# A change to a kernel

A Trainium2 kernel in Tile. Each change is traced through the code before it is run; then its result is given, and at the end why.

## The inputs

From the reference program:

~~~python
D_MODEL = 1024
BATCH = 1
SEQ = 1024
DEPTH = 1
DEC_BATCH = 1
DEC_SEQ = 64
PAST_LEN = 512
CHUNK = 64
N_HEADS_A = 16
N_KV_A = 4
HEAD_DIM_A = 64
GROUP_A = N_HEADS_A // N_KV_A
WINDOW = 128
WINDOW_CHUNKS = WINDOW // CHUNK
BAND = (WINDOW_CHUNKS + 1) * CHUNK
ROT_DIM = HEAD_DIM_A // 4
ROPE_THETA = 500000.0
WIDTH_A = N_HEADS_A * HEAD_DIM_A
KV_WIDTH_A = N_KV_A * HEAD_DIM_A
N_HEADS_B = 8
HEAD_DK_B = 128
HEAD_DV_B = 128
CONV_W = 4
QK_WIDTH_B = N_HEADS_B * HEAD_DK_B
WIDTH_B = N_HEADS_B * HEAD_DV_B
CONV_CH = 2 * QK_WIDTH_B + WIDTH_B
SPLITS = (WIDTH_A, KV_WIDTH_A, KV_WIDTH_A, WIDTH_A, CONV_CH, N_HEADS_B, N_HEADS_B, WIDTH_B, D_MODEL, D_MODEL)
D_IN = sum(SPLITS)
ALPHA = (2.0 * DEPTH) ** 0.25
BETA_INIT = (8.0 * DEPTH) ** -0.25
LN_EPS = 1e-5
RMS_EPS = 1e-6
L2_EPS = 1e-6
NEG_INF = -1e30
kernel_name = "hybrid_swa_sink_gated_deltanet_stream_step"
_first_inputs = setup_inputs
_narrow_inputs = setup_inputs
~~~

The reference program's inputs, by name, type and shape:

~~~text
x_prompt: float32 [1, 1024, 1024]
x_sample: float32 [1, 64, 1024]
cache_attn_k: float32 [1, 128, 4, 64]
cache_attn_v: float32 [1, 128, 4, 64]
state_conv: float32 [1, 3, 3072]
state_delta: float32 [1, 8, 128, 128]
w_in: float32 [1024, 8720]
attn_sinks: float32 [16]
conv_w: float32 [4, 3072]
a_log: float32 [8]
dt_bias: float32 [8]
delta_norm_w: float32 [128]
w_o_attn: float32 [1024, 1024]
w_o_delta: float32 [1024, 1024]
w_out: float32 [1024, 1024]
ln_g: float32 [1024]
ln_b: float32 [1024]
~~~

## The kernel

This version passes the check below. Parts that the changes do not touch are left out, as marked.

~~~python
import itertools
from contextlib import ExitStack, contextmanager, nullcontext
import numpy as np
import concourse.bacc as bacc
import concourse.bass as bass
import concourse.tile as tile
from concourse import mybir
from concourse.bass_utils import run_bass_kernel_spmd
F32 = mybir.dt.float32
F32R = mybir.dt.float32r
I32 = mybir.dt.int32
U8 = mybir.dt.uint8
# ... lines 13 to 17 left out
D = 1024
SEQ = 1024
DEC = 64
NT = SEQ + DEC
KT = 8
PAST = 512
CH = 64
NCH = SEQ // CH + 1
NPAIR = 4
ALPHA = 2.0 ** 0.25
LN_EPS = 1e-5
RMS_EPS = 1e-6
# ... lines 30 to 37 stand in the diff
BLOCKS = (70000, 76000, 52000, 79000)
NORM = 11984
STEP = (2200, 2100, 1450)
PROD = 3672
# ... lines 42 to 48 stand in the diff
        self.nc, self.tc, self.I, self.O = nc, tc, I, O
        self.n = 0
        self.order = EARLY
        self.hp = 0
        self.wn = 0
# ... lines 54 to 57 left out
    def urgent(self):
        tc = self.tc
        p = tc.cur_priority
        tc.cur_priority = self.hp
        yield
        self.hp = tc.cur_priority
        tc.cur_priority = p
    def t(self, pool, shape, tag, dt=F32, bufs=None):
        kw = {} if bufs is None else {"bufs": bufs}
        return pool.tile(shape, dt, tag=tag, name=self.nm(tag), **kw)
    def ps(self, shape=(128, 512)):
        return self.bgp.tile([128, 512], F32, tag="bg", name=self.nm("bg"), bufs=5)
    def pjt(self):
        return self.pjp.tile([128, 512], F32, tag="pj", name=self.nm("pj"), bufs=3)
    def split(self, hi, lo, raw):
        self.nc.scalar.activation(hi, raw, AF.Copy)
        self.nc.vector.tensor_tensor(lo, raw, hi.bitcast(F32), ALU.subtract)
    def rsqrt(self, out, a, tag, w):
# ... lines 76 to 78 left out
        m = out.shape[0]
        ti, tf = ti[:m], tf[:m]
        nc.vector.tensor_scalar(ti, a.bitcast(I32), 1, None, ALU.logical_shift_right)
        nc.vector.tensor_scalar(out.bitcast(I32), ti, -1.0, float(0x5F3759DF), ALU.mult, ALU.add)
        for _ in range(3):
# ... lines 84 to 91 stand in the diff
        tc = self.tc
        need = 0
        base = tc.cur_priority
        lead, rest = base, base + 400_000
        for want in chain:
            lead = tc.cur_priority
            tc.cur_priority = rest
            need += want * scale
            while need > 0:
                n = next(fill, None)
                if n is None:
                    need = 0
                else:
                    need -= n
            rest = tc.cur_priority
            tc.cur_priority = lead
        tc.cur_priority = rest
    @staticmethod
    def drain(work):
        for _ in work:
            pass
    def weights(self, parts=1, also=None):
        nc = self.nc
        with self.urgent():
            raw = self.t(self.wp, [128, KT, 128], "wraw", bufs=2)
            hi = self.t(self.wp, [128, KT, 128], "whi", F32R, bufs=2)
            lo = self.t(self.wp, [128, KT, 128], "wlo", F32R, bufs=2)
            for i in range(parts):
                k = slice(i * KT // parts, (i + 1) * KT // parts)
                nc.sync.dma_start(raw[:, k], self.I["w_tiles"][self.wn][:, k])
# ... lines 122 to 136 left out
    def project(self, evac, edge=False, w=None, soon=False):
        hi, lo = w or self.weights()
        pss = [None] * 3
        if edge:
            for g, (a, n) in enumerate(GROUPS):
                pss[g] = self.ps() if bool(w) == EDGE else self.pjt()
            for i, kt in enumerate(self.order):
                for g, (a, n) in enumerate(GROUPS):
                    yield from self.mm3(pss[g][:, :n], hi, lo, kt, a, n, i == 0, i == KT - 1)
            with self.urgent():
                for g, (a, n) in enumerate(GROUPS):
                    evac(g, a, n, pss[g][:, :n])
        else:
            for g, (a, n) in enumerate(GROUPS):
                ps = self.pjt()
                for kt in range(KT):
                    yield from self.mm3(ps[:, :n], hi, lo, kt, a, n, kt == 0, kt == KT - 1)
                with self.urgent() if soon else nullcontext():
                    evac(g, a, n, ps[:, :n])
    def load_x(self):
        nc = self.nc
        raw = self.t(self.pl, [128, KT, NT], "pl")
        self.ring = [self.t(self.rp, [128, 2, NT], "ring", F32R) for _ in range(KT)]
        self.w0 = []
# ... lines 161 to 167 stand in the diff
            step = 1 if g == 0 else 2
            ks = range(0, KT, step)
            def also(i):
                for k in (2 * i, 2 * i + 1):
                    load(k, step, a, n, nc.sync)
            if g < 2:
                self.w0.append(self.weights(4 if g == 0 else 2, also if g == 0 else None))
            with self.urgent():
                if g > 0:
                    for k in ks:
                        load(k, step, a, n, nc.sync)
                for kt in range(KT):
                    xk = self.ring[kt]
                    self.split(xk[:, 0, a : a + n], xk[:, 1, a : a + n], raw[:, kt, a : a + n])
    def fetch(self, src, raw, order=range(KT)):
        for kt in order:
            self.nc.sync.dma_start(raw[kt], src[kt])
    def refill(self, raw, src, order):
        self.order = order
        self.fetch(src, raw, [k for k in order if k < len(raw)])
        w = self.weights()
        raw = list(raw)
# ... lines 190 to 195 left out
    def reload(self, raw):
        new = []
        for kt in self.order:
            with self.urgent():
                xk = self.t(self.rp, [128, 2, NT], "ring", F32R)
                self.split(xk[:, 0, :], xk[:, 1, :], raw[kt])
            new.append(xk)
        self.ring = [new[self.order.index(kt)] for kt in range(KT)]
    def consts(self):
        nc, I = self.nc, self.I
        cf = self.t(self.cp, [128, 2 * 128 + 2 * 64], "cf")
        nc.sync.dma_start(cf, I["cf"])
        c = lambda i: cf[:, i * 128 : (i + 1) * 128]
        self.ident, self.stru2 = c(0), c(1)
        self.later = self.t(self.cp, [128, 128], "later", F32R)
        nc.scalar.activation(self.later, self.stru2, AF.Copy)
# ... lines 212 to 218 stand in the diff
        nc.sync.dma_start(sm, I["small"])
        self.convw = sm[:, 0:96].rearrange("p (t j) -> p t j", j=4)
        self.sconv = sm[:, 96:168].rearrange("p (t j) -> p t j", j=3)
        self.alog, self.dtb, self.dnw = sm[:, 168:172], sm[:, 172:176], sm[:, 176:177]
        self.sink = sm[:, 177:185].rearrange("p (g u) -> p g u", u=2)
        self.m4, self.m16, self.m32, self.m64 = sm[:, 185:189], sm[:, 189:191], sm[:, 191:195], sm[:, 195:197]
# ... lines 225 to 247 stand in the diff
            ps = self.pjt()
            o = ps[:m, :272]
            for kt in range(KT):
                if t < 8:
                    xh, xl = (self.ring[kt][:, s, t * 128 : t * 128 + m] for s in (0, 1))
                    self.mm(o, xh, hi[:, kt], kt == 0, False)
                    self.mm(o, xl, hi[:, kt], False, False)
                    self.mm(o, xh, lo[:, kt], False, kt == KT - 1)
                else:
                    self.mm(ps[:, :272], rest[:, kt], hi[:, kt], kt == 0, False)
                    self.mm(ps[:, :272], rest[:, kt], lo[:, kt], False, kt == KT - 1)
            nc.scalar.activation(self.V[:m, t, :], ps[:m, :256], AF.Copy)
# ... lines 260 to 268 stand in the diff
        self.mm(sw[:, :144], swap, abt.rearrange("p t c -> p (t c)"))
        sw = sw[:, :144].rearrange("p (t c) -> p t c", c=16)
        gb = self.t(self.rq, [128, 18, 8], "gb")
        g4 = gb.rearrange("p (t two) c -> p t two c", two=2)
        nc.vector.tensor_copy(g4[0:64, :, 0, :], abt[0:64, :, 0:8])
        nc.vector.tensor_copy(g4[64:128, :, 0, :], sw[64:128, :, 8:16])
        nc.vector.tensor_copy(g4[0:64, :, 1, :], sw[0:64, :, 0:8])
        nc.vector.tensor_copy(g4[64:128, :, 1, :], abt[64:128, :, 8:16])
        gbr = gb.rearrange("p c k -> p k c")
        W = [128, 4, NCH]
        tt = lambda s: self.t(self.rq, W, s)
# ... lines 280 to 282 left out
        nc.scalar.activation(ex, aa, AF.Exp, scale=-1.0)
# ... lines 284 to 291 left out
        be = self.t(self.cp, W, "beta")
# ... lines 293 to 298 left out
        ps = self.ps()
        cols = 4 * NCH
        for i, m in enumerate((tri2, self.stru2, onelo, onehi)):
            self.mm(ps[:, i * cols : (i + 1) * cols], m, gf)
        dec = self.t(self.cp, [128, 4, 4, NCH], "dec")
        nc.scalar.activation(dec.rearrange("p a b c -> p (a b c)"), ps[:, : 4 * cols], AF.Exp)
        self.egc, self.kd, egl0, egl1 = (dec[:, i] for i in range(4))
# ... lines 306 to 388 stand in the diff
            dst = (self.gA, self.gB)[i // 8]
            def ev(g, a, n, ps):
                th = self.t(self.mp, [128, 384], "gt", bufs=3)
                nc.scalar.activation(th[:, :n], ps, AF.Tanh, scale=0.5)
                nc.sync.dma_start(dst[i % 8, :, a : a + n], th[:, :n])
            yield from self.project(ev)
# ... lines 395 to 418 stand in the diff
                    nc.vector.tensor_reduce(mx[:, hf, b : b + 1], ps[:, b * 192 + off : b * 192 + off + nk], AX.X, ALU.max)
            else:
                nc.vector.tensor_reduce(mx[:, hf, :nb], ps[:, : 192 * nb].rearrange("p (b k) -> p b k", k=192), AX.X, ALU.max)
        ns = self.nsink[:, 2 * gp : 2 * gp + 2, u, None].to_broadcast([128, 2, nb])
        nc.vector.scalar_tensor_tensor(nm[:, :, :nb], mx[:, :, :nb], -0.125, ns, ALU.mult, ALU.min)
        nc.vector.tensor_tensor(es[:, :, :nb], nm[:, :, :nb], ns, ALU.subtract)
        nc.scalar.activation(es[:, :, :nb], es[:, :, :nb], AF.Exp)
        P = self.t(self.at, [128, 2, 384], "P", bufs=2)
        for hf, ps in enumerate(sc):
            for b, off, k0, nk in spans:
                k = slice(b * 192 + off, b * 192 + off + nk)
# ... lines 430 to 432 left out
        for hf in range(2):
            for b, off, k0, nk in spans:
                k = slice(b * 192 + off, b * 192 + off + nk)
                nc.vector.tensor_scalar(P[:, hf, k], P[:, hf, k], sm[:, hf, b : b + 1], None, ALU.mult)
        return P
    def flip(self, cp, P):
        nc = self.nc
        PT = self.t(self.at, [128, 3, 2, 128], "PT", bufs=2)
        if cp == 0:
            parts = [(1, 128, 64), (2, 256, 128)]
        elif cp == 8:
            parts = [(0, 0, 128), (1, 128, 64)]
        else:
            parts = [(0, 0, 128), (1, 128, 128), (2, 256, 128)]
        for hf in range(2):
            ps = self.pjt() if hf else self.ps()
            for j, c0, w in parts:
                self.tr(ps[:w, j * 128 : (j + 1) * 128], P[:, hf, c0 : c0 + w])
            ev = nc.vector.tensor_copy if hf else nc.scalar.copy
            if 0 < cp < 8:
                ev(PT[:, :, hf, :], ps[:, :384].rearrange("p (j m) -> p j m", m=128))
            else:
                for j, c0, w in parts:
                    ev(PT[:w, j, hf, :], ps[:w, j * 128 : (j + 1) * 128])
        return PT
    def values(self, cp, gp, u, PT, o):
        full, lw, up = slice(0, 128), slice(0, 64), slice(64, 128)
        if cp == 8:
            terms = [[(self.cv, full, 0), (self.V[:, 8], lw, 1)]]
        elif cp == 0:
            terms = [[(self.V[:, 0], lw, 1)], [(self.V[:, 0], full, 2)]]
        else:
            terms = [
                [(self.V[:, cp - 1], full, 0), (self.V[:, cp], lw, 1)],
                [(self.V[:, cp], full, 2), (self.V[:, cp - 1], up, 1)],
            ]
        for b, tl in enumerate(terms):
            for i, (v, p, j) in enumerate(tl):
                for hf in range(2):
                    g = 2 * gp + hf
# ... lines 473 to 496 stand in the diff
            if i < len(units):
                P[units[i]] = self.scores(*units[i])
# ... lines 499 to 504 stand in the diff
                prev = [None]
                def ev(g, a, n, ps, s=s, h=h, ct=ct, prev=prev):
                    pre = self.t(self.bp, [128, 390], "pre", bufs=2)
                    if g == 0:
                        nc.gpsimd.memset(pre[:, 0:3], 0.0)
                    else:
                        nc.gpsimd.tensor_copy(pre[:, 0:3], prev[0][:, 384:387])
                    if g < 2:
                        nc.scalar.activation(pre[:, 3 : 3 + n], ps, AF.Copy)
                        w = n
                    else:
                        nc.scalar.activation(pre[:, 3:259], ps[:, :256], AF.Copy)
                        nc.gpsimd.tensor_copy(pre[:, 259:262], self.sconv[:, ct, :])
                        nc.scalar.activation(pre[:, 262:326], ps[:, 256:320], AF.Copy)
                        w = 323
                        nc.gpsimd.tensor_copy(self.ncv[:, ct, 0, :], pre[:, 256:259])
                        nc.gpsimd.tensor_copy(self.ncv[:, ct, 1, :], pre[:, 323:326])
                    acc = self.t(self.bp, [128, 384], "acc", bufs=2)
                    th = self.t(self.mp, [128, 384], "gt", bufs=3)
                    cw = lambda j: self.convw[:, ct, j : j + 1]
                    nc.scalar.activation(acc[:, :w], pre[:, 0:w], AF.Copy, scale=cw(0))
                    for j in range(1, 4):
                        nc.vector.scalar_tensor_tensor(acc[:, :w], pre[:, j : j + w], cw(j), acc[:, :w], ALU.mult, ALU.add)
                    nc.scalar.activation(th[:, :w], acc[:, :w], AF.Tanh, scale=0.5)
                    for i, m in ((0, n),) if g < 2 else ((0, 256), (259, 64)):
                        c = (a + (i and 256)) // CH
                        o = qkv[:, s, c : c + m // CH, h, :]
# ... lines 532 to 538 stand in the diff
        for h in range(2):
            def ev(g, a, n, ps):
                th = self.t(self.mp, [128, 384], "gt", bufs=3)
                nc.scalar.activation(th[:, :n], ps, AF.Tanh, scale=0.5)
                nc.vector.scalar_tensor_tensor(th[:, :n], th[:, :n], 1.0, ps, ALU.add, ALU.mult)
                nc.sync.dma_start(self.zsd[2 * p + h, :, a : a + n], th[:, :n])
            last = p == NPAIR - 1
            yield from self.project(ev, edge=last and h == 1, soon=last)
    def logs(self, p, grp):
        c0, n = grp
        S = [128, n, 64]
# ... lines 550 to 555 left out
    def decay(self, grp, gm):
        nc = self.nc
        n = grp[1]
        S = [128, n, 64]
        ps = self.ps()
# ... lines 561 to 566 left out
    def products(self, grp, qkv, d, dt):
        nc = self.nc
        c0, n = grp
        cs = slice(c0, c0 + n)
        S = [128, n, 64]
        ps = self.ps()
# ... lines 573 to 582 left out
    def blocks(self, p, d):
        nc = self.nc
        MT = d["MT"]
        W = [128, NCH]
        rk, F, nF, nk = (self.t(self.bp, W, s, bufs=2) for s in ("rk", "F", "nF", "nk"))
# ... lines 588 to 611 left out
        T = tf.rearrange("p (b i j) -> p b i j", b=2, j=16)
# ... lines 613 to 625 left out
    def prep(self, p, grp, qkv, d, e):
        nc = self.nc
        c0, n = grp
        cs = slice(c0, c0 + n)
# ... lines 630 to 635 left out
        def spread(dst, src, m, w):
            S = [128, n, m.shape[1], w]
# ... lines 638 to 650 left out
        B = [128, n, 128]
        spread(X, d["XC"][:, cs], self.m16, 16)
        spread(V, d["UC"][:, cs], self.m16, 16)
        ps = turn(k2)
# ... lines 655 to 664 left out
        ps = turn(v2)
# ... lines 666 to 680 left out
        ps = turn(q2)
# ... lines 682 to 748 left out
    def steps(self, p, qkv, d):
# ... lines 750 to 753 left out
        for gi, (c0, n) in enumerate(CGROUPS):
# ... lines 755 to 763 left out
            self.drain(side)
# ... lines 765 to 770 left out
        rq, ro = (self.t(self.bp, [128, NCH], s, bufs=2) for s in ("rq", "ro"))
# ... lines 772 to 781 left out
        for c0, n in CGROUPS:
# ... lines 783 to 810 left out
            def ev(g, a, n, ps):
                tg = self.t(self.mp, [128, 384], "gt", bufs=3)
                nc.sync.dma_start(tg[:, :n], self.gA[t, :, a : a + n])
                nc.vector.scalar_tensor_tensor(tg[:, :n], tg[:, :n], 1.0, ps, ALU.add, ALU.mult)
                nc.sync.dma_start(self.hA[t, :, a : a + n], tg[:, :n])
            yield from self.project(ev, edge=t in (0, 7), w=None if t else w)
    def out_b(self, w):
# ... lines 818 to 820 left out
        for t in range(8):
            def ev(g, a, n, ps):
                tg = self.t(self.mp, [128, 384], "gt", bufs=3)
                ha = self.t(self.fp, [128, 384], "ha", bufs=2)
                nc.sync.dma_start(ha[:, :n], self.hA[t, :, a : a + n])
                nc.sync.dma_start(tg[:, :n], self.gB[t, :, a : a + n])
                nc.vector.scalar_tensor_tensor(tg[:, :n], tg[:, :n], 1.0, ps, ALU.add, ALU.mult)
                nc.vector.tensor_tensor(self.h[:, t, a : a + n], ha[:, :n], tg[:, :n], ALU.add)
            if t:
                for kt in (t - 1,) if t < 7 else (6, 7):
                    with self.urgent():
                        raw = self.t(self.wp, [128, D], "wraw", bufs=2)
# ... lines 833 to 835 left out
    def final(self):
        nc, I = self.nc, self.I
        whi, wlo = self.wo
        new = []
        for kt in range(KT):
# ... lines 841 to 845 left out
        rest = self.rest(self.t(self.wp, [128, KT, 128], "wlo", F32R, bufs=2), new)
        lng = self.t(self.pl, [128, 2, D], "pl")
        nc.sync.dma_start(lng, I["ln"])
        for t in (0, 1, 2, 3, 8, 4, 5, 6, 7):
# ... lines 850 to 854 left out
            first, last, half = t == 0, t == 7, t == 8
            parts = ((0, 512), (512, 256), (768, 256)) if last else ((0, 512), (512, 512))
            np_ = len(parts)
            pss = [self.ps() if first else self.pjt() for _ in parts]
            order = [(kt, i) for kt in range(KT) for i in range(np_)] if first else [(kt, i) for i in range(np_) for kt in range(KT)]
            for kt, i in order:
                c0, w = parts[i]
                cs = slice(c0, c0 + w)
# ... lines 863 to 877 left out
    def rest(self, dst, ring):
        for kt in range(KT):
            self.nc.gpsimd.tensor_copy(dst[:, kt].rearrange("p (s n) -> p s n", s=2), ring[kt][:, :, NT - 64 :].bitcast(F32))
        return dst
    def layer_norm(self, t, m, r, st, lng, cuts):
# ... lines 883 to 886 left out
        keep = self.tc.keep_in_program_order if cuts > 1 else lambda i: i
        cols = [slice(i * D // cuts, (i + 1) * D // cuts) for i in range(cuts)]
# ... lines 889 to 893 left out
        work = center()
# ... lines 895 to 904 left out
        self.drain(work)
# ... lines 906 to 912 left out
    def fills(self, qkv):
        gates = iter(range(16 - sum(GATES), 16))
# ... lines 915 to 928 left out
        self.pa = [pa[:, k] for k in range(PBW // NT)]
        w = self.refill(self.pa, self.prodA, LATE)
        yield from self.out_a(w)
    def run(self):
        tc = self.tc
        with ExitStack() as es:
            pool = lambda name, **kw: es.enter_context(tc.tile_pool(name=name, bufs=1, **kw))
            self.cp = pool("cp")
            self.tiny = pool("tiny")
            self.rp = es.enter_context(tc.tile_pool(name="rp", bufs=8))
            self.wp = pool("wp")
# ... lines 940 to 962 stand in the diff
                        fill = self.fills(qkv)
                        next(fill)
                        before = iter(())
                        for p in range(NPAIR):
                            while self.ready[p] < READY[0]:
                                next(fill)
                            self.weave(self.both(before, self.ahead(p, qkv[p], D[p])), fill)
                            while self.ready[p] < READY[1]:
                                next(fill)
                            self.weave(self.steps(p, qkv[p], D[p]), fill)
                            before = self.norm(p, qkv[p], D[p])
                        self.weave(before, fill)
                        self.drain(fill)
                        w = self.refill(self.pa, self.prodB, EARLY)
                with tc.tile_pool(name="plc", bufs=2) as self.pl:
                    with tc.tile_pool(name="fp", bufs=1) as self.fp:
                        self.drain(self.out_b(w))
# ... lines 980 to 991 left out
    for gp in range(2):
# ... lines 993 to 995 left out
def tables():
# ... lines 997 to 1000 left out
    rope = np.zeros((128, 2, NT), np.float32)
# ... lines 1002 to 1009 left out
    same = (i[:, None] // 64) == (i[None, :] // 64)
# ... lines 1011 to 1020 left out
    cg = np.concatenate([swap, tri2, onelo, onehi], axis=1)
# ... lines 1022 to 1025 left out
def kernel(x_prompt, x_sample, cache_attn_k, cache_attn_v, state_conv, state_delta, w_in, attn_sinks, conv_w,
# ... lines 1027 to 1034 left out
    cols = kc + qc + [1536 + t for t in qc]
    gates = iter([6672 + 128 * t + ar for t in range(16)])
# ... lines 1037 to 1043 left out
    tiles = [lay(w[:, np.concatenate(cols)], len(cols))]
    tiles.append(lay(a(w_o_attn)[np.concatenate(qc)], 8))
    tiles.append(lay(a(w_o_delta), 8))
    ev, od = np.arange(0, 8, 2), np.arange(1, 8, 2)
    vab = np.concatenate([1280 + np.arange(256), 5632 + ev, 5640 + ev, 5632 + od, 5640 + od])
    rope, cf, cg, masks = tables()
# ... lines 1050 to 1056 left out
    ck = a(cache_attn_k)[0].reshape(128, 2, 2, 64).transpose(2, 3, 1, 0).reshape(128, 2, 128)
    ins = {
        "xT": c(x.T).reshape(KT, 128, NT),
        "x_tok": c(x),
        "w_tiles": c(np.concatenate(tiles, axis=0)),
        "w_vab": c(w[:, vab]).reshape(KT, 128, 272),
        "w_out": c(a(w_out)).reshape(KT, 128, D),
        "rope": rope,
        "cf": cf,
        "cg": cg,
        "masks": masks,
        "small": c(small),
        "cache_k": c(ck),
        "cache_v": c(a(cache_attn_v)[0].reshape(128, 256)),
# ... lines 1071 to 1077 stand in the diff
        Build(nc, tc, I, O).run()
    r = run_bass_kernel_spmd(nc, [ins], core_ids=[0]).results[0]
    y = r["o_y"]
    nk = lambda v: c(v.reshape(2, 64, 2, 128).transpose(3, 2, 0, 1)).reshape(1, 128, 4, 64)
    nv = lambda v: v.reshape(1, 128, 4, 64)
    nconv = c(r["o_nc"].transpose(2, 3, 1, 0)).reshape(2, 1, 3, 3072)
    return (y[None, :SEQ], y[None, SEQ:], nk(r["o_nkp"]), nv(r["o_nvp"]), nconv[0], r["o_nd"][0][None],
            nk(r["o_nks"]), nv(r["o_nvs"]), nconv[1], r["o_nd"][1][None])
~~~

## The check

Each version is built for the chip and then run in the instruction-level simulator with its race detector on. The run must end, and the outputs must be finite and agree with the reference within bounds. A version can fail by a data race, a semaphore race, a deadlock, NaN or inf, wrong values, a read of memory that it has not written, or a refusal by the build. The simulator fills memory that was never written with NaN and refuses most reads of bytes that still belong to an earlier tile. Tile gives a tile its slot at its first write; tiles of one tag take their slots in the order in which the code first writes them, while other ready work may be reordered; a deadlock over slots is found when the kernel is built.

## Change 1, to the kernel above

~~~diff
--- before.py
+++ after.py
@@ -30,8 +30,10 @@
 L2_EPS = 1e-6
 GROUPS = ((0, 384), (384, 384), (768, 320))
 PBW = 6 * NT
-EARLY, LATE = (0, 1, 2, 3, 4, 5, 6, 7), (2, 3, 4, 5, 6, 7, 0, 1)
+EARLY, LATE, LATER = (0, 1, 2, 3, 4, 5, 6, 7), (2, 3, 4, 5, 6, 7, 0, 1), (4, 5, 6, 7, 0, 1, 2, 3)
 KW = SEQ + 128 + DEC
+HN = NT // 4
+QUARTERS = tuple((i * HN, HN) for i in range(4))
 SWAPMASK = [i + 8 if i < 8 else i - 8 if i < 16 else i for i in range(32)]
 HS = (slice(0, 64), slice(64, 128))
 SHORT = 2310
@@ -42,7 +44,7 @@
 UNIT = 8797
 EDGE = False
 READY = (4, 6)
-GATES = (0, 1, 1, 1)
+GATES = (0, 1, 1, 0)
 CGROUPS = ((0, 4), (4, 4), (8, 4), (12, 4), (16, 1))
 class Build:
     def __init__(self, nc, tc, I, O):
@@ -84,8 +86,8 @@
             nc.vector.tensor_tensor(tf, out, out, ALU.mult)
             nc.vector.scalar_tensor_tensor(tf, tf, -0.5, a, ALU.mult, ALU.mult)
             nc.vector.scalar_tensor_tensor(out, tf, 1.5, out, ALU.add, ALU.mult)
-    def mm(self, o, l, r, start=True, stop=True):
-        self.tc.keep_in_program_order(self.nc.tensor.matmul(o, l, r, start=start, stop=stop))
+    def mm(self, o, l, r, start=True, stop=True, skip=False):
+        self.tc.keep_in_program_order(self.nc.tensor.matmul(o, l, r, start=start, stop=stop, skip_group_check=skip))
     def tr(self, o, x):
         self.tc.keep_in_program_order(self.nc.tensor.transpose(o, x, self.ident))
     def weave(self, chain, fill, scale=1.0):
@@ -161,7 +163,7 @@
         def load(k, step, a, n, q):
             q.dma_start(raw[:, k : k + step, a : a + n], self.I["xT"][k : k + step, :, a : a + n].rearrange("k p n -> p k n"))
         with self.urgent():
-            act = self.t(self.mp, [128, 384], "gt", bufs=3)
+            act = self.t(self.pl, [128, 8], "act")
             nc.gpsimd.memset(act[:, 0:1], 0.0)
             nc.scalar.activation(act[:, 0:1], act[:, 0:1], AF.Copy)
         for g, (a, n) in enumerate(GROUPS):
@@ -212,7 +214,7 @@
         c = lambda i: cf[:, 256 + i * 64 : 256 + (i + 1) * 64]
         self.cmask, self.id64 = (c(i) for i in range(2))
         self.masks = self.t(self.cp, [128, 2, 32], "masks", U8)
-        mf = self.t(self.mp, [128, 2, 32], "gt", bufs=3)
+        mf = self.t(self.pl, [128, 2, 32], "mf")
         nc.sync.dma_start(mf, I["masks"])
         nc.vector.tensor_copy(self.masks, mf)
         sm = self.t(self.cp, [128, 24 * 4 + 24 * 3 + 4 + 4 + 1 + 8 + 12], "sm")
@@ -225,23 +227,129 @@
         self.nsink = self.t(self.cp, [128, 4, 2], "nsink")
         nc.vector.tensor_scalar(self.nsink, self.sink, -1.0, None, ALU.mult)
         self.ncv = self.t(self.cp, [128, 24, 2, 3], "ncv")
+    def sums_x(self):
+        nc = self.nc
+        self.T = {}
+        late = []
+        for k in range(4):
+            xr = self.t(self.vb, [128, 2, NT], "xr", bufs=2)
+            nc.sync.dma_start(xr, self.I["xT"].rearrange("(h k) p n -> k p h n", h=2)[k])
+            xv = xr.rearrange("p k (g h n) -> p k h g n", g=2, h=2)
+            b11, b12, b21, b22 = xv[:, 0, 0], xv[:, 0, 1], xv[:, 1, 0], xv[:, 1, 1]
+            tm = {i: self.t(self.vb, [128, 2, HN], f"tm{i}", bufs=4 if i == 4 else 1) for i in (1, 2, 3, 4)}
+            for i, x, y in ((1, b12, b11), (2, b22, tm[1]), (3, b22, b12), (4, b21, tm[2])):
+                nc.gpsimd.tensor_tensor(tm[i], x, y, ALU.subtract)
+            for i in (2, 1, 3):
+                d = self.T[i, k] = self.t(self.rp2, [128, 2, 2, HN], "ring2", F32R, bufs=12)
+                self.split(d[:, 0], d[:, 1], tm[i])
+            late.append(tm[4])
+        return late
+    def place_last(self, src):
+        for k in range(4):
+            d = self.ring[k].rearrange("p s (g h n) -> p s h g n", g=2, h=2)[:, :, 1]
+            self.split(d[:, 0], d[:, 1], src[k])
+    def restore_x(self):
+        raws = []
+        for j in range(2):
+            raw = self.t(self.wp, [128, 2, 2, HN], "wraw", bufs=2)
+            for k in range(2):
+                src = self.I["xT"][2 * j + k].rearrange("p (g h n) -> p h g n", g=2, h=2)[:, 1]
+                self.nc.sync.dma_start(raw[:, k], src)
+            raws += [raw[:, 0], raw[:, 1]]
+        with self.urgent():
+            self.place_last(raws)
+    def operand(self, name, k, g):
+        if name[0] == "T" and name != "T4":
+            d = self.T[int(name[1]), k]
+            return d[:, 0, g], d[:, 1, g]
+        kt, h = {"B11": (k, 0), "T4": (k, 1), "B21": (4 + k, 0), "B22": (4 + k, 1)}[name]
+        c = slice((2 * g + h) * HN, (2 * g + h + 1) * HN)
+        return self.ring[kt][:, 0, c], self.ring[kt][:, 1, c]
+    def weights7(self):
+        nc = self.nc
+        out = []
+        with self.urgent():
+            raw = []
+            for m in range(2):
+                r = self.t(self.wp, [128, KT, 128], "wraw", bufs=2)
+                nc.sync.dma_start(r, self.I["w_tiles"][self.wn + m])
+                raw.append(r)
+            self.wn += 2
+            a11, a12, a21, a22 = (raw[m][:, 4 * k : 4 * k + 4] for m in range(2) for k in range(2))
+            S = self.t(self.ws, [128, 4, 4, 128], "sums")
+            s1, s2, s3, s4 = (S[:, i] for i in range(4))
+            sub = lambda d, x, y, op: nc.gpsimd.tensor_tensor(d, x, y, op)
+            sub(s1, a21, a22, ALU.add)
+            sub(s2, s1, a11, ALU.subtract)
+            sub(s3, a11, a21, ALU.subtract)
+            sub(s4, a12, s2, ALU.subtract)
+            for i, x in enumerate((a11, a12, s2, s1, s3, a22, s4)):
+                pool, tag, bufs = ((self.wp, "whi", 2), (self.wp, "wlo", 2), (self.ws, "wx", 3), (self.ws, "wx", 3))[self.wi % 4]
+                self.wi += 1
+                w = self.t(pool, [128, KT, 128], tag, F32R, bufs=bufs)
+                self.split(w[:, :4], w[:, 4:], x)
+                out.append((w[:, :4], w[:, 4:]))
+        return out
+    def product(self, ps, w, name, g, first, last):
+        hi, lo = w
+        for k in range(4):
+            xh, xl = self.operand(name, k, g)
+            for i, (l, r) in enumerate(((hi, xh), (hi, xl), (lo, xh))):
+                self.mm(ps[:, :HN], l[:, k], r, first and k == 0 and i == 0, last and k == 3 and i == 2, True)
+                yield HN
+    def stream(self, jobs):
+        nc = self.nc
+        tail = None
+        def keep(ps):
+            u = self.t(self.ws, [128, HN], "u", bufs=4)
+            with self.urgent():
+                nc.scalar.activation(u, ps[:, :HN], AF.Copy)
+            return u
+        for evac in jobs:
+            W = self.weights7()
+            for g in range(2):
+                cols = (2 * g * HN, (2 * g + 1) * HN)
+                A = self.pjt()
+                yield from self.product(A, W[0], "B11", g, True, False)
+                p1 = keep(A)
+                if tail:
+                    yield from tail
+                B = self.pjt()
+                yield from self.product(B, W[1], "B21", g, True, True)
+                evac(0, cols[0], B[:, :HN], p1)
+                yield from self.product(A, W[2], "T2", g, False, False)
+                u2 = keep(A)
+                C = self.pjt()
+                yield from self.product(C, W[3], "T1", g, True, False)
+                yield from self.product(A, W[4], "T3", g, False, False)
+                u3 = keep(A)
+                evac(1, cols[1], C[:, :HN], u3)
+                def rest(evac=evac, W=W, g=g, cols=cols, A=A, C=C, u2=u2):
+                    yield from self.product(A, W[5], "T4", g, False, True)
+                    evac(1, cols[0], A[:, :HN], None)
+                    yield from self.product(C, W[6], "B22", g, False, True)
+                    evac(0, cols[1], C[:, :HN], u2)
+                tail = rest()
+        yield from tail
+    def land(self, dst, ps, add):
+        with self.urgent():
+            if add is None:
+                self.nc.scalar.activation(dst, ps, AF.Copy)
+            else:
+                self.nc.vector.tensor_tensor(dst, ps, add, ALU.add)
     def vab(self):
         nc, I = self.nc, self.I
-        wt = self.t(self.pl, [128, 2, KT, 272], "pl", F32R)
+        wt = self.t(self.vb, [128, 2, KT, 272], "wt", F32R)
         hi, lo = wt[:, 0], wt[:, 1]
         for k in (0, 4):
             wr = self.t(self.wp, [128, 4, 272], "wraw", bufs=2)
             with self.urgent():
                 nc.sync.dma_start(wr, I["w_vab"][k : k + 4].rearrange("k p c -> p k c"))
                 self.split(hi[:, k : k + 4], lo[:, k : k + 4], wr)
-        cg = []
-        for i in range(2):
-            c = self.t(self.mp, [128, 256], "gt", bufs=3)
-            nc.scalar.dma_start(c, I["cg"][:, i * 256 : (i + 1) * 256])
-            cg += [c[:, :128], c[:, 128:]]
         self.V = self.t(self.ap, [128, 9, 256], "V")
-        abt = self.t(self.rq, [128, 9, 16], "abt")
+        abt = self.t(self.ap, [128, 9, 16], "abt")
         rest = self.rest(self.t(self.wp, [128, KT, 128], "whi", F32R, bufs=2), self.ring)
+        late = self.sums_x()
         nc.vector.memset(abt, 0.0)
         for t in range(9):
             m = 128 if t < 8 else 64
@@ -260,9 +368,16 @@
             nc.scalar.activation(abt[:m, t, :], ps[:m, 256:272], AF.Copy)
         for dst, c in ((self.V, slice(0, 256)), (abt, slice(256, 272))):
             nc.vector.tensor_tensor(dst[:m, 8, :], ps[64:128, c], dst[:m, 8, :], ALU.add)
-        return abt, cg
-    def gates(self, abt, cg):
-        nc = self.nc
+        with self.urgent():
+            self.place_last(late)
+        return abt
+    def gates(self, abt):
+        nc = self.nc
+        cg = []
+        for i in range(4):
+            c = self.t(self.rq, [128, 128], f"cg{i}")
+            nc.scalar.dma_start(c, self.I["cg"][:, i * 128 : (i + 1) * 128])
+            cg.append(c)
         swap, tri2, onelo, onehi = cg
         yield 24 * 384
         sw = self.ps()
@@ -306,83 +421,97 @@
         self.egl = (egl0, egl1)
         self.negc = self.t(self.cp, W, "negc")
         nc.vector.tensor_scalar(self.negc, self.egc, -1.0, None, ALU.mult)
-    def rope(self, ps, a, n):
-        nc = self.nc
-        raw, sh = (self.t(self.rq, [128, 384], s, bufs=2)[:, :n] for s in ("rraw", "rsh"))
-        nc.scalar.activation(raw, ps, AF.Copy)
+    def rope(self, raw, sh, a, n):
+        nc = self.nc
         nc.vector.stream_shuffle(sh, raw, SWAPMASK)
         nc.vector.tensor_tensor(sh, sh, self.sinT[:, a : a + n], ALU.mult)
         nc.vector.tensor_tensor(raw, raw, self.cosT[:, a : a + n], ALU.mult)
-        return raw, sh
+    def load_rope(self, pool):
+        cs = self.t(pool, [128, 2, NT], "cs")
+        self.nc.sync.dma_start(cs, self.I["rope"])
+        self.cosT, self.sinT = cs[:, 0], cs[:, 1]
     def branch_a_keys(self):
         nc, I = self.nc, self.I
-        self.kpp = kp = self.tc.tile_pool(name="kp", bufs=1)
-        self.kT = self.t(kp.__enter__(), [128, 2, KW], "kT")
-        nc.sync.dma_start(self.kT[:, :, SEQ : SEQ + 128], I["cache_k"])
         self.cv = self.t(self.ap, [128, 256], "cv")
         nc.sync.dma_start(self.cv, I["cache_v"])
-        self.rqp = rq = self.tc.tile_pool(name="rq", bufs=1)
-        self.rq = rq.__enter__()
-        cs = self.t(self.rq, [128, 2, NT], "cs")
-        nc.sync.dma_start(cs, I["rope"])
-        self.cosT, self.sinT = cs[:, 0], cs[:, 1]
+        self.load_rope(self.pl)
+        def put(gp, src, dst):
+            n = src.shape[-1]
+            for s, part in enumerate(self.key_parts(src)):
+                nc.sync.dma_start(self.k_d[s, gp][:, dst : dst + n], part.bitcast(F32))
         for g, (a, n) in enumerate(GROUPS):
             for gp in range(2):
                 ps = self.ps()[:, :n]
                 for kt in range(KT):
                     self.drain(self.mm3(ps, *self.w0[gp], kt, a, n, kt == 0, kt == KT - 1))
-                raw, sh = self.rope(ps, a, n)
+                raw, sh = (self.t(self.pl, [128, 384], x, bufs=2)[:, :n] for x in ("rraw", "rsh"))
+                nc.scalar.activation(raw, ps, AF.Copy)
+                self.rope(raw, sh, a, n)
+                nc.vector.tensor_tensor(raw, raw, sh, ALU.add)
                 w = min(n, SEQ - a)
-                for o, c in ((a, slice(0, w)), (SEQ + 128, slice(w, n))):
-                    if c.stop > c.start:
-                        nc.vector.tensor_tensor(self.kT[:, gp, o : o + c.stop - c.start], raw[:, c], sh[:, c], ALU.add)
-        nc.sync.dma_start(self.O["o_nkp"], self.kT[:, :, SEQ - 128 : SEQ])
-        nc.sync.dma_start(self.O["o_nks"], self.kT[:, :, KW - 128 : KW])
-    def spread_keys(self):
-        with self.tc.tile_pool(name="kt2", bufs=1) as pool:
-            for gp in range(2):
-                parts = [self.t(pool, [128, KW], s, F32R) for s in ("khi", "klo")]
-                self.split(*parts, self.kT[:, gp])
-                for s in range(2):
-                    self.nc.sync.dma_start(self.k_d[s, gp], parts[s].bitcast(F32))
-                yield
-        self.kpp.__exit__(None, None, None)
-        self.load_keys(self.kp, slice(0, SEQ))
-        yield
-    def load_keys(self, dst, cols):
-        for s in range(2):
-            for hf in range(2):
-                for half in HS:
-                    self.nc.sync.dma_start(dst[half, s, hf].bitcast(F32), self.k_d[s, :, HS[hf], cols].rearrange("g r x -> r g x"))
-    def branch_a_project(self, gates):
-        nc = self.nc
-        for t in range(8):
-            if t % 2 == 0:
-                q = self.t(self.pl, [128, 2, NCH, 2, CH], "pl", F32R)
-            def ev(g, a, n, ps):
-                raw, sh = self.rope(ps, a, n)
+                put(gp, raw[:, :w], a)
+                if g == 2:
+                    put(gp, raw[:, w:], SEQ + 128)
+                    nc.sync.dma_start(self.O["o_nkp"][:, gp], raw[:, w - 128 : w])
+                    nc.sync.dma_start(self.O["o_nks"][:, gp, 64:128], raw[:, w:])
+        ck = self.t(self.pl, [128, 2, 128], "ck")
+        nc.sync.dma_start(ck, I["cache_k"])
+        for gp in range(2):
+            put(gp, ck[:, gp], SEQ)
+        nc.sync.dma_start(self.O["o_nks"][:, :, 0:64], ck[:, :, 64:128])
+    def key_parts(self, src):
+        n = src.shape[-1]
+        parts = [self.t(self.pl, [128, 384], x, F32R, bufs=2)[:, :n] for x in ("khi", "klo")]
+        self.split(*parts, src)
+        return parts
+    def load_keys(self, gp, c0, n):
+        k = self.t(self.at, [128, 2, 2, 256], "keys", F32R, bufs=2)
+        for half in HS:
+            src = self.k_d[:, gp, :, c0 : c0 + n].rearrange("s (h r) x -> r s h x", h=2)
+            self.nc.sync.dma_start(k[half, :, :, :n].bitcast(F32), src)
+        return k
+    def front(self, gates):
+        nc = self.nc
+        self.done = False
+        def query(j):
+            def ev(m, a, ps, add):
+                raw, sh = (self.t(self.rq, [128, HN], x, bufs=2) for x in ("rraw", "rsh"))
+                self.land(raw, ps, add)
+                self.rope(raw, sh, a, HN)
                 nc.vector.tensor_tensor(raw, raw, sh, ALU.add)
-                self.split(*(q[:, s, a // CH : (a + n) // CH, t % 2] for s in range(2)), raw.rearrange("p (c i) -> p c i", i=CH))
-            work = self.project(ev)
-            if t == 0:
-                self.weave(gates, work)
-            self.drain(work)
-            if t % 2:
-                nc.sync.dma_start(self.qd[t // 2].rearrange("s p x -> p s x"), q.rearrange("p s c i q -> p s (c i q)").bitcast(F32))
-        self.rqp.__exit__(None, None, None)
-        self.sz = self.t(self.pl, [128, KT, NT], "pl")
-        self.kp = self.t(self.pl, [128, 2, 2, 2, SEQ], "pl", F32R)
-        keys = self.spread_keys()
-        for t in range(8):
-            def ev(g, a, n, ps):
-                th = self.t(self.mp, [128, 384], "gt", bufs=3)
-                nc.scalar.activation(th[:, :n], ps, AF.Tanh, scale=0.5)
-                nc.vector.scalar_tensor_tensor(self.sz[:, t, a : a + n], th[:, :n], 1.0, ps, ALU.add, ALU.mult)
-            self.drain(self.project(ev))
-            next(keys, None)
+                q = self.t(self.rq, [128, 2, HN], "qsp", F32R, bufs=2)
+                self.split(q[:, 0], q[:, 1], raw)
+                dst = self.qd[j].rearrange("s p (m n) -> p s m n", m=2)[:, :, m, a : a + HN]
+                nc.sync.dma_start(dst, q.bitcast(F32))
+            return ev
+        def gate(dst, t, silu):
+            def ev(m, a, ps, add):
+                src = ps
+                if add is not None:
+                    src = self.t(self.ws, [128, HN], "gs", bufs=5)
+                    self.land(src, ps, add)
+                th = self.t(self.ws, [128, HN], "gs", bufs=5)
+                nc.scalar.activation(th, src, AF.Tanh, scale=0.5)
+                if silu:
+                    nc.vector.scalar_tensor_tensor(th, th, 1.0, src, ALU.add, ALU.mult)
+                nc.sync.dma_start(dst[t + m, :, a : a + HN], th)
+            return ev
+        def jobs():
+            for j in range(4):
+                yield query(j)
+            for j in range(4):
+                yield gate(self.zA, 2 * j, True)
+            self.done = True
+            for i in range(0, 16 - sum(GATES), 2):
+                yield gate((self.gA, self.gB)[i // 8], i % 8, False)
+        work = self.stream(jobs())
+        self.weave(gates, work)
+        while not self.done:
+            next(work)
         nc.sync.dma_start(self.O["o_nvp"], self.V[:, 7, :])
         nc.sync.dma_start(self.O["o_nvs"][0:64], self.cv[64:128, :])
         nc.sync.dma_start(self.O["o_nvs"][64:128], self.V[0:64, 8, :])
+        return work
     def gate_project(self, tiles):
         nc = self.nc
         for i in tiles:
@@ -395,24 +524,27 @@
     def scores(self, cp, gp, u):
         nc = self.nc
         if cp == 8:
-            spans = [(0, 0, 0, 192)]
+            spans, window = [(0, 0, 0, 192)], (SEQ, 192)
         elif cp == 0:
-            spans = [(0, 128, 0, 64), (1, 64, 0, 128)]
+            spans, window = [(0, 128, 0, 64), (1, 64, 0, 128)], (0, 128)
         else:
-            c = 2 * cp
-            spans = [(0, 0, (c - 2) * 64, 192), (1, 0, (c - 1) * 64, 192)]
+            spans, window = [(0, 0, 0, 192), (1, 0, 64, 192)], (128 * (cp - 1), 256)
+        if u == 0:
+            self.keys = self.load_keys(gp, *window)
         nb = len(spans)
         mx, nm, es, sm = (self.t(self.at, [128, 2, 2], s, bufs=2) for s in ("mx", "nm", "es", "smm"))
-        keys = self.ks if cp == 8 else self.kp
+        keys = self.keys
         sc = [self.ps() for _ in range(2)]
-        q = self.t(self.at, [128, 2, 256], "q", F32R, bufs=3)
+        q = self.t(self.at, [128, 2, 2, 2, 64], "q", F32R, bufs=2)
         for s in range(2):
-            src = self.qd[2 * gp + u, s].rearrange("(h r) x -> r h x", h=2)
-            nc.sync.dma_start(q[HS[s], :, : 128 * nb].bitcast(F32), src[:, :, 256 * cp : 256 * cp + 128 * nb])
+            src = self.qd[2 * gp + u, s].rearrange("(h r) (m n) -> r m h n", h=2, m=2)
+            for m in range(2):
+                c = src[:, m, :, 128 * cp : 128 * cp + 64 * nb].rearrange("r h (b i) -> r h b i", i=64)
+                nc.sync.dma_start(q[HS[s], :, :nb, m].bitcast(F32), c)
         for b, off, k0, nk in spans:
             for hf in range(2):
                 for s in range(2):
-                    self.mm(sc[hf][:, b * 192 + off : b * 192 + off + nk], q[:, hf, 128 * b : 128 * b + 128], keys[:, s, hf, gp, k0 : k0 + nk], s == 0, s == 1)
+                    self.mm(sc[hf][:, b * 192 + off : b * 192 + off + nk], q[:, hf, b].rearrange("p m i -> p (m i)"), keys[:, s, hf, k0 : k0 + nk], s == 0, s == 1)
         for hf, ps in enumerate(sc):
             if cp == 0:
                 for b, off, k0, nk in spans:
@@ -473,24 +605,23 @@
                     self.mm(o[b][HS[hf], 128 * u : 128 * u + 128], v[p, g * 64 : g * 64 + 64], PT[p, j, hf], i == 0, i == len(tl) - 1)
     def attention(self):
         nc = self.nc
-        self.ks = self.t(self.at, [128, 2, 2, 2, KW - SEQ], "ks", F32R)
-        self.load_keys(self.ks, slice(SEQ, KW))
         units = [(cp, gp, u) for cp in range(9) for gp in range(2) for u in range(2)]
         P, PT, o = {}, {}, None
         for i in range(len(units) + 2):
             if i > 1:
                 cp, gp, u = unit = units[i - 2]
                 n = 1 if cp == 8 else 2
+                cols = slice(128 * cp, 128 * cp + 64 * n)
                 if u == 0:
                     o = [self.ps() for _ in range(n)]
+                    z = self.t(self.at, [128, 4, 128], "z", bufs=2)[:, :, : 64 * n]
+                    nc.sync.dma_start(z, self.zA[4 * gp : 4 * gp + 4, :, cols].rearrange("t p n -> p t n"))
                 self.values(cp, gp, u, PT.pop(unit), o)
                 if u == 1:
-                    s = self.sz[:, 4 * gp : 4 * gp + 4, 128 * cp : 128 * cp + 64 * n].rearrange("p t (b q) -> p t b q", q=64)
+                    s = z.rearrange("p t (b q) -> p t b q", q=64)
                     for b in range(n):
                         nc.vector.tensor_tensor(s[:, :, b], o[b][:, :256].rearrange("p (t q) -> p t q", q=64), s[:, :, b], ALU.mult)
-                    if gp == 1 and cp in (3, 7, 8):
-                        lo, hi = {3: (0, 512), 7: (512, 1024), 8: (1024, NT)}[cp]
-                        nc.sync.dma_start(self.prodA[:, :, lo:hi].rearrange("t p n -> p t n"), self.sz[:, :, lo:hi])
+                    nc.sync.dma_start(self.prodA[4 * gp : 4 * gp + 4, :, cols].rearrange("t p n -> p t n"), z)
             if 0 < i <= len(units):
                 unit = units[i - 1]
                 PT[unit] = self.flip(unit[0], P.pop(unit))
@@ -499,6 +630,7 @@
             yield UNIT
     def pair_project(self, p, qkv):
         nc = self.nc
+        self.order = LATER if p == 0 else EARLY
         for s in range(3):
             for h in range(2):
                 ct = 8 * s + 2 * p + h
@@ -532,7 +664,7 @@
                         v = lambda x: x[:, i : i + m].rearrange("p (c t) -> p c t", t=CH)
                         nc.vector.scalar_tensor_tensor(o, v(th), 1.0, v(acc), ALU.add, ALU.mult)
                     prev[0] = pre
-                yield from self.project(ev)
+                yield from self.project(ev, edge=p + s + h == 0)
                 self.ready[p] += 1
     def zb_project(self, p):
         nc = self.nc
@@ -940,23 +1072,31 @@
             self.pjp = pool("pjp", space=PSUM)
             self.bgp = pool("bgp", space=PSUM)
             dp = pool("dp", space=DRAM)
-            self.prodA, self.prodB, self.gA, self.gB, self.zsd, self.hA = (
-                dp.tile([8, 128, NT], F32, tag=s, name=s) for s in ("prodA", "prodB", "gA_d", "gB_d", "zs_d", "hA_d"))
+            self.prodA, self.prodB, self.gA, self.gB, self.zsd, self.hA, self.zA = (
+                dp.tile([8, 128, NT], F32, tag=s, name=s) for s in ("prodA", "prodB", "gA_d", "gB_d", "zs_d", "hA_d", "zA_d"))
             self.k_d = dp.tile([2, 2, 128, KW], F32, tag="k_d", name="k_d")
             self.qd = dp.tile([4, 2, 128, 2 * NT], F32, tag="q_d", name="q_d")
             self.hp = tc.cur_priority
             tc.cur_priority = self.hp + 1_000_000
-            with tc.tile_pool(name="mp", bufs=1) as self.mp:
-                with tc.tile_pool(name="pla", bufs=2) as self.pl:
+            self.wi = 0
+            scope = lambda name: tc.tile_pool(name=name, bufs=1)
+            with scope("ap") as self.ap:
+                with scope("pla") as self.pl:
                     self.load_x()
                     self.consts()
-                    with tc.tile_pool(name="ap", bufs=1) as self.ap:
-                        self.branch_a_keys()
-                        self.branch_a_project(self.gates(*self.vab()))
-                        gates = self.gate_project(range(16 - sum(GATES)))
-                        with tc.tile_pool(name="at", bufs=1) as self.at:
-                            self.weave(self.attention(), gates)
-                        self.drain(gates)
+                    self.branch_a_keys()
+                with scope("rp2") as self.rp2:
+                    with scope("vb") as self.vb:
+                        abt = self.vab()
+                    with scope("ws") as self.ws:
+                        with scope("rq") as self.rq:
+                            self.load_rope(self.rq)
+                            work = self.front(self.gates(abt))
+                        with scope("at") as self.at:
+                            self.weave(self.attention(), work)
+                            self.drain(work)
+                        self.restore_x()
+            with tc.tile_pool(name="mp", bufs=1) as self.mp:
                 with tc.tile_pool(name="plb", bufs=2) as self.plb:
                     with tc.tile_pool(name="bp", bufs=1) as self.bp:
                         qkv, D = {}, [{} for _ in range(NPAIR)]
@@ -1071,7 +1211,7 @@
         "state_delta": c(a(state_delta)[0]),
         "ln": c(np.broadcast_to(np.stack([a(ln_g), a(ln_b)])[None], (128, 2, D))),
     }
-    nc = bacc.Bacc("TRN2", target_bir_lowering=False, num_devices=1)
+    nc = bacc.Bacc("TRN2", target_bir_lowering=False, num_devices=1, dynamic_dma_scratch_size=1024)
     I = {k: nc.dram_tensor(k, v.shape, mybir.dt.from_np(v.dtype), kind="ExternalInput").ap() for k, v in ins.items()}
     O = {k: nc.dram_tensor(k, s, F32, kind="ExternalOutput").ap() for k, s in OUTS.items()}
     with tile.TileContext(nc) as tc:
~~~

### Trace

1. The hunks in order.
 - Constants: LATER order, HN = 272, GATES sum 3 to 2.
 - `mm` gains a `skip` flag.
 - `act` and `mf` move from tag `gt` to pool `pla`.
 - New Winograd code: `sums_x`, `place_last`, `restore_x`, `operand`, `weights7`, `product`, `stream`, `land`. Tags `xr`, `tm1..4`, `ring2` (12), `sums`, `wx` (3), `u` (4); PSUM tag `pj`.
 - `vab` gets pool `vb`; `gates` loads `cg0..3` into `rq`.
 - `branch_a_keys` sends split keys to `k_d`; `load_keys` becomes a window load into `keys` (2).
 - `front` replaces `branch_a_project`.
 - `scores` and `attention` take keys from `k_d`, queries from `qd`, z from `zA`.
 - `pair_project` sets `order` and its first `edge`; scopes reordered; DMA scratch 1024.

2. Is the algebra right? `xv` splits columns as (g h n) = 2·2·272 = 1088. s2 = a21+a22−a11 and s4 = a12−s2. T1 = b12−b11, T2 = b22−T1, T3 = b22−b12, and `tm[4]` = b21−T2, the negative of the usual T4. A collects a11·b11, then s2·T2, then s3·T3; u2 and u3 are copied out on the way. C holds s1·T1. `evac(1, cols[1], C, u3)` is C22, A + a22·tm4 is C21, C + s4·b22 + u2 is C12, and B + p1 is C11. All four match.

3. Does overwriting the ring lose data? `place_last` fills the h=1 half of ring[0..3], which is b12. No product names "B12", so nothing needs it in `stream`. The `vab` matmuls and `self.rest` that read it are traced earlier, so Tile orders the write after them. `restore_x` puts columns [:, 1] of xT[0..3] back before the pair phase, again through tracked ring tiles. Closed.

4. Are the accumulation flags sound? Only the first matmul of A, B and C has `start=True`; each tile is a whole 2 KiB bank. The Trainium skill's PSUM page says a first matmul clears bits across its bank and quadrants, and here no two open groups share a bank. Partial reads through `keep` are synchronised reads, which the page allows, and the same-tile dependencies order them against the next accumulation.

5. Weight slots: seven sets per job, with tags cycling whi, wlo, wx, wx by `wi`. Job 0 takes whi 0,4; wlo 1,5; wx 2,3,6, which is 2+2+3 = 7 slots. Job 1's first set (wi 7, wx) waits for a slot such as that of wi 2, last read by T2 of g=1, before the tail. The sets that need the slots of wi 5 and 6 wait for the tail, and are not read before it in job 1. No cycle here. `u` has at most u2, u3, p1 and a dying p1 against four slots.

6. How many `pj` slots does `stream` hold? `pjt` has bufs=3. One `product` is 4·3 = 12 matmuls, each yielding 272; a group g is 84 matmuls. Counting from the first write of the new A:
 - 1–12: new A (B11).
 - 13–24: the old tail finishes old A (T4).
 - 25–36: the tail finishes old C (B22).
 - 37–48: B.
 - 49–60: A (T2).
 - 61–72: C (T1).
 - 73–84: A (T3).

 From 1 through 23, old A, old C and new A are all live: three of three. Old A needs matmul 24 before its `evac` can read and release it. By itself this works: new A takes the slot that old B left, since slots come from a free pool, and B follows once old A and C are out.

7. Who else takes `pj` while `stream` runs? `attention` is woven with `work`, and `flip`, unchanged, has `ps = self.pjt() if hf else self.ps()`. Each flip therefore writes one `pj` tile by `self.tr`. Both `tr` and `mm` end in `self.tc.keep_in_program_order(...)`, so PE work runs in the order it was written. Can a flip land in positions 1–23?

8. The starting position. `front` leaves at `while not self.done: next(work)`. `self.done = True` is set when `jobs()` is asked for the first gate job; `stream` then makes weights and issues one matmul of the new A before it yields. If the `gates` weave ended before that, position is 1 on leaving; 1344 matmuls precede it, far more than the visible yield 24·384 asks for.

9. The weave by hand, UNIT = 8797, scale 1.
 - i=0: scores only. need 8797, 33 matmuls (8976), need −179; position 34.
 - i=1: flip at 34. Old A is out; old C and new A are held, one slot free. Fine. need 8618, 32 matmuls (8704), need −86; position 66.
 - i=2: flip at 66. A and C are held, B evacuated by vector without PE help. Fine. need 8711, 33 matmuls; position 99, which is 15 of the next group.
 - i=3: flip at 15. Old A has 3 of its last 12 matmuls, old C has none of its 12, new A has its first 12. All three slots are live.

10. Does anything release a slot for that flip? Old A's release needs matmuls 16–24; old C's needs 25–36; new A's needs still later ones. All are written after the flip's transposes and pinned behind them on PE. The hf=1 transposes wait for a `pj` slot, and the slot waits for matmuls behind those transposes. The lead/rest priorities do not help, since the pinned order is that of writing. That is a cycle over slots.

11. Does the result hang on the exact offset? Steps are 32 or 33, so three steps move about 13 round a ring of 84, while the dangerous window is 23 wide. With 36 flips and 7 gate jobs (1176 matmuls, about 36 units' worth), another offset also hits the window. The earlier code held one `pj` tile at a time in its non-edge gate projection, so it had no such window.

12. Remaining places. Key columns: prompt 0–1023, cache at SEQ, new keys at SEQ+128; `scores` for cp 8 reads (SEQ, 192), all written. `z` for cp < 8 reads 128 columns and `zA` is fully written by the four silu jobs before `done`. `nc.gpsimd.tensor_tensor` in `sums_x` and `weights7` touches SBUF only. The SBUF total cannot be formed from the printed lines.

13. Ranking: the slot cycle of steps 9 and 10 is met while the kernel is built, before any value exists. No competing fault appeared in the algebra, the DRAM traffic or the operands. The forecast is a deadlock over the `pj` slots between `flip` and `stream`.

Verdict before the run: it deadlocks (chance of passing: 10 in 100).

### Result

The version deadlocked.

~~~text
DeadlockException: Deadlock detected!
Tile wx_271_1762 (needed by I-1763, InstActivation from kernel.py::75) is waiting for a slot of tag 'wx' of pool 'ws' (bufs=3); all of that tag's slots are held by wx_266_1747, wx_267_1750, wx_270_1759.
Tile wraw_347_2311 (needed by I-2312, InstDMACopy from kernel.py::275) is waiting for a slot of tag 'wraw' of pool 'wp' (bufs=2); all of that tag's slots are held by wraw_308_2039, wraw_309_2041.
Tile sums_310_2043 (needed by I-2044, InstTensorTensor from kernel.py::281) is waiting for a slot of tag 'sums' of pool 'ws' (bufs=1); all of that tag's slots are held by sums_264_1739.
Tile wlo_316_2063 (needed by I-2064, InstActivation from kernel.py::75) is waiting for a slot of tag 'wlo' of pool 'wp' (bufs=2); all of that tag's slots are held by wlo_269_1756, wlo_312_2051.
If the tiles on a line above must be live at the same time, raise bufs= for their tag or give some of them another tag.
  line 1217, in kernel: with tile.TileContext(nc) as tc:
~~~

## Trying a fix

The first line is the fault: `wx_271` finds `wx_266`, `wx_267`, `wx_270` on its three slots. After `sums_264` these are sets 6, 1, 2, 5 of job 3, whose `self.wi` starts at 21. The cycle thus gives one job four `wx` sets. W[6] is read in the g=0 tail; W[1] and W[2] are read once more after it, and W[5] later still, all in pinned PE order. Step 5 followed only jobs 0 and 1. The `wraw`, `sums`, `wlo` lines are later jobs queued behind. The rotation `[self.wi % 4]` set it off; indexing by `i` gives whi 0,4, wlo 1,5, wx 2,3,6, seven slots without more space. Steps 6 to 10 describe a second slip over `pj`, unreached here: `flip` needs a fourth slot, so it should use `bg`.

~~~diff
--- before.py
+++ after.py
@@ -285,6 +285,5 @@
             sub(s4, a12, s2, ALU.subtract)
             for i, x in enumerate((a11, a12, s2, s1, s3, a22, s4)):
-                pool, tag, bufs = ((self.wp, "whi", 2), (self.wp, "wlo", 2), (self.ws, "wx", 3), (self.ws, "wx", 3))[self.wi % 4]
-                self.wi += 1
+                pool, tag, bufs = ((self.wp, "whi", 2), (self.wp, "wlo", 2), (self.ws, "wx", 3), (self.ws, "wx", 3))[i % 4]
                 w = self.t(pool, [128, KT, 128], tag, F32R, bufs=bufs)
                 self.split(w[:, :4], w[:, 4:], x)
@@ -578,5 +577,5 @@
             parts = [(0, 0, 128), (1, 128, 128), (2, 256, 128)]
         for hf in range(2):
-            ps = self.pjt() if hf else self.ps()
+            ps = self.ps()
             for j, c0, w in parts:
                 self.tr(ps[:w, j * 128 : (j + 1) * 128], P[:, hf, c0 : c0 + w])
@@ -1079,5 +1078,4 @@
             self.hp = tc.cur_priority
             tc.cur_priority = self.hp + 1_000_000
-            self.wi = 0
             scope = lambda name: tc.tile_pool(name=name, bufs=1)
             with scope("ap") as self.ap:
~~~

Each set now reuses the slot of the same set one job earlier, whose last read precedes the new set's first read on PE. In `bg`, `values` holds two slots across units and `scores` needs two; `flip` takes one at a time and the copies free it without PE, so five suffice. No tile is added. The risk is a value, race or space fault that the deadlock hid, or a slot taken in left-out lines. Chance of passing: 77 in 100.

The patched version was refused by the build.

~~~text
ValueError: Unable to balance aps with more than 3 dims for APs keys_466_3130 and k_d_82 with shapes [64, 4, 1, 128] and [64, 2, 2, 128]; aps [[1024, 64], [256, 4], [1, 1], [1, 128]] and [[1216, 64], [311296, 2], [77824, 2], [1, 128]]
  Generated at kernel.py:470
  line 1215, in kernel: with tile.TileContext(nc) as tc:
~~~

### A second try, on top of the first

The `wx` lines no longer appear: the first fault is gone, and the refusal it hid now shows. In `load_keys`, `k[half, :, :, :n]` has s at 512 and h at 256, which fold to [256, 4]; in `k_d` s steps 311296 and h 77824, which cannot fold. The common form is [64, 2, 2, 128], four dims against three allowed. The rearrange "s (h r) x -> r s h x", added by the change, set it off. One DMA per s leaves [64, 2, n]. The query load in `scores` has the same slip where nb is 2: in the tile h and b fold to [128, 4], in `qd` b and i fold to 128, and h steps 139264, so the common form is [64, 2, 2, 64]. One DMA per hf leaves [64, nb, 64]. Loads and stores of `z`, `qd` and `restore_x` have three dims.

~~~diff
--- before.py
+++ after.py
@@ -467,6 +467,7 @@
         k = self.t(self.at, [128, 2, 2, 256], "keys", F32R, bufs=2)
         for half in HS:
-            src = self.k_d[:, gp, :, c0 : c0 + n].rearrange("s (h r) x -> r s h x", h=2)
-            self.nc.sync.dma_start(k[half, :, :, :n].bitcast(F32), src)
+            for s in range(2):
+                src = self.k_d[s, gp, :, c0 : c0 + n].rearrange("(h r) x -> r h x", h=2)
+                self.nc.sync.dma_start(k[half, s, :, :n].bitcast(F32), src)
         return k
     def front(self, gates):
@@ -539,6 +540,7 @@
             src = self.qd[2 * gp + u, s].rearrange("(h r) (m n) -> r m h n", h=2, m=2)
             for m in range(2):
-                c = src[:, m, :, 128 * cp : 128 * cp + 64 * nb].rearrange("r h (b i) -> r h b i", i=64)
-                nc.sync.dma_start(q[HS[s], :, :nb, m].bitcast(F32), c)
+                for hf in range(2):
+                    c = src[:, m, hf, 128 * cp : 128 * cp + 64 * nb].rearrange("r (b i) -> r b i", i=64)
+                    nc.sync.dma_start(q[HS[s], hf, :nb, m].bitcast(F32), c)
         for b, off, k0, nk in spans:
             for hf in range(2):
~~~

Every patched DMA has at most three dims on both sides and moves the same bytes to the same places, so the refusal should go in both loads. Each keys tile now takes four DMAs and each q tile eight; no tile or slot is added, and Tile tracks the new writes as before. What remains is a fault that neither run could reach: another refusal in later code, a race, or wrong values. Chance of passing: 80 in 100.

The patched version passed the check.

The run confirms the patched version in the simulator; it was not run on a chip. The patch cures both build faults. It gives up `flip`'s alternation between `pj` and `bg`. No run tested the `flip` hunk or the query-load hunk alone, so neither is proven needed. The first try's "gives one job four `wx` sets" counts too few: job 2, whose `self.wi` starts at 14, also takes four, sets 0, 1, 4 and 5. It does not lock, since W[5] can take the slot of W[0], whose last read stands before the first read of W[5]; in job 3 no holder is free before W[6] is read. "Loads and stores of `z`, `qd` and `restore_x` have three dims" is too wide: the query load reads `qd` and had four where nb is 2.

## Why change 1 failed

Where PE reads both tiles, a tile may wait only for a slot whose last reader stands before the waiting tile's first reader in pinned PE order. Before the change, `project` used one `hi`, `lo` pair from `weights`, each tag with two slots.

Second rule: after both sides of a DMA are split to a common form, at most three dims may remain. The old loads indexed `s` and `hf` in `load_keys` and had contiguous query rows.

On a chip. The build stops while the instructions are being ordered, so no program exists and nothing reaches a chip.

The trace in hindsight. The outcome was reached by a wrong cause: step 13's "a deadlock over the `pj` slots between `flip` and `stream`". No line of the message names `pj`.

Step 5 held the real place and cleared it with "No cycle here": it counted job 0 and looked no further than job 1.

Step 8's "1344 matmuls precede it" is false: eight jobs are 8·168 = 1344, less the 24 of the outstanding tail, so 1320.

Step 12's "fully written by the four silu jobs before `done`" is false for the same reason: the outstanding tail of the last silu job still writes columns 544 to 815 of tile 7 and 816 to 1087 of tile 6 of `zA` after `done`. This does no harm, since the tail ends at position 36 and `z` first reads those columns for cp 4.

Step 13 found no competing fault in "the algebra, the DRAM traffic or the operands". The weight slots are not on that list, and the DRAM traffic did hold a fault: step 12 checked which key columns are read, not how many dims the loads have.

The `pj` count of steps 6 to 10 recounts (positions 34, 66, 99, so 15), but no run shows that cycle by itself. The patched version lacks it, since `flip` there takes only `self.ps()`.

To carry over. When a rotating counter picks the tag and its period does not divide the number of tiles per job, count each tag's tiles for every starting residue. Then compare the last read of the holder that is released first with the first read of the waiting tile in pinned order. For a rearranged DMA, also count the dims left once both sides are split alike.
